# A change to a kernel

A Trainium2 kernel in raw Bass. Each change is traced through the code before it is run; then its result is given, and at the end why.

## The inputs

From the reference program:

~~~python
D_MODEL = 1024
BATCH = 1
SEQ = 256
DEPTH = 2
N_A_LAYERS = DEPTH // 2
N_B_LAYERS = DEPTH - N_A_LAYERS
RET_HEADS = 4
RET_QK_DIM = D_MODEL // RET_HEADS
RET_V_DIM = 2 * RET_QK_DIM
RET_CHUNK = 128
RET_THETA = 10000.0
RET_IN_WIDTH = 2 * RET_HEADS * RET_QK_DIM + 2 * RET_HEADS * RET_V_DIM
DIFF_HEADS = 8
DIFF_HEAD_DIM = D_MODEL // (2 * DIFF_HEADS)
DIFF_V_DIM = 2 * DIFF_HEAD_DIM
ROPE_THETA = 500000.0
ROPE_DIM = DIFF_HEAD_DIM // 4
Q_BLOCK = 128
PEER_HEADS = 8
PEER_N_KEYS = 128
PEER_N_EXPERTS = PEER_N_KEYS * PEER_N_KEYS
PEER_KEY_DIM = 256
PEER_TOPK = 16
PEER_CHUNK = 128
DN_ALPHA = (2 * DEPTH) ** 0.25
DN_BETA = (8 * DEPTH) ** -0.25
LN_EPS = 1e-5
DEPTH_2 = 1
CHUNK = 64
D_A = D_MODEL // 2
N_A = 64
H_A = D_A // N_A
LORA_W = max(32, int(round(1.8 * D_A ** 0.5 / 32)) * 32)
LORA_A = max(32, int(round(1.8 * D_A ** 0.5 / 32)) * 32)
LORA_G = max(32, int(round(0.6 * D_A ** 0.8 / 32)) * 32)
LNX_EPS = 64e-5
D_B = D_MODEL // 2
HD_B = 64
def setup_inputs(seed=0):
    out = dict(first_inputs(seed))
    for name, value in second_inputs(seed + 1).items():
        if name != "x":
            out[name + "_2"] = value
    return out
def setup_inputs(seed=0):
    import zlib
    import numpy as np
    out = dict(_drawn_inputs(seed))
    spreads = {}
    factors = {'diff_subln_g': 6.605,
     'rwkv_w_up_2': 8.0,
     'rwkv_a0_2': 5.395,
     'rwkv_k_k_2': 4.751,
     'rwkv_k_a_2': 3.59,
     'rwkv_lnx_g_2': 4.011,
     'rwkv_lnx_b_2': 8.0,
     'fox_q_norm_2': 7.01,
     'fox_k_norm_2': 7.829,
     'ffn2_norm_2': 3.04}
    for name, (base, spread) in spreads.items():
        noise = np.random.default_rng([zlib.crc32(name.encode()), seed]).standard_normal(out[name].shape)
        drawn = base * np.exp(spread * noise) if base else spread * noise
        out[name] = __import__('jax').numpy.asarray(drawn.astype(out[name].dtype))
    for name, factor in factors.items():
        out[name] = (out[name] * factor).astype(out[name].dtype)
    return out
~~~

## The kernel

This version passes the check below. Parts that the changes do not touch are left out, as marked.

~~~python
import math
from contextlib import ExitStack
import numpy as np
import concourse.bass as bass
from concourse import mybir
F32 = mybir.dt.float32
U32 = mybir.dt.uint32
FR = mybir.dt.float32r
ALU = mybir.AluOpType
ACT = mybir.ActivationFunctionType
AX = mybir.AxisListType.X
T = 256
DM = 1024
UNIT = 1024
NR = 6
NH = 4
ALPHA = 4.0 ** 0.25
LN_EPS = 1e-5
# ... lines 19 to 34 left out
NCOL = _n
# ... lines 36 to 43 left out
NCON = _n
# ... lines 45 to 48 left out
    def add(name, idx, by="V"):
# ... lines 50 to 65 left out
    for half in range(2):
# ... lines 67 to 96 left out
TILE = {(name, idx): i for i, (name, idx, _) in enumerate(TILES)}
SPLIT = [i for i, (_, _, by) in enumerate(TILES) if by]
NTH = {i: m for m, i in enumerate(SPLIT)}
class Signal:
    def __init__(self, sem):
        self.sem, self.n, self.value = sem, 0, {}
    def done(self, ins, *name):
        ins.then_inc(self.sem, 1)
        self.n += 1
        if name:
            self.value[name] = self.n
    def also(self, *name):
        self.value[name] = self.n
# ... lines 110 to 117 left out
def as32(ap):
    return ap.bitcast(F32)
def program(nc, A, out):
    ctx = ExitStack()
    with ctx:
        def sb(name, n):
            return ctx.enter_context(nc.sbuf_tensor(name, [128, n], F32))
        def sem(name):
# ... lines 126 to 132 left out
        W, WF = both("W", 32768)
        ring, low_part = zip(*[both(f"ring{i}", UNIT) for i in range(NR)])
        hi = [sbr(f"hi{i}", UNIT) for i in range(NH)]
        xTt, xTr = both("xT", 4096)
        xt = sb("x", 2048)
        oht, ohr = both("oht", 2048)
        gbt = xTt[:, 0:2048]
        con = sb("con", NCON)
        col = sb("col", NCOL)
# ... lines 142 to 147 stand in the diff
        def C(name, w=None):
            return con[:, CON[name]:CON[name] + (w or CONW[name])]
        ident = C("ident")
# ... lines 151 to 153 left out
        def prow(r, n):
            return A["prow"][r:r + 1, 0:n].broadcast_to([128, n])
# ... lines 156 to 165 left out
            def parts(self, chunks, at=None):
                if at is not None:
                    self.top = at
                self.top = o = -(-self.top // 128) * 128
                self(chunks * 512)
                return WF[:, o:o + chunks * 512].rearrange("p (c t) -> p c t", c=chunks)
        mm = Signal(sem("s_matmul"))
        hid = Signal(sem("s_hi"))
        lo_v = Signal(sem("s_lo_vector"))
        lo_p = Signal(sem("s_lo_gpsimd"))
        act = Signal(sem("s_scalar"))
        dve = Signal(sem("s_vector"))
        pool = Signal(sem("s_gpsimd"))
        s_arrive = [sem(f"s_weight{i}") for i in range(NR)]
        s_keys = sem("s_keys")
        s_first = sem("s_first")
        s_aside = sem("s_aside")
        s_out = sem("s_out")
        load_sem = {}
        counting = [True]
        def at(signal, *name):
            return signal.sem, 0 if counting[0] else signal.value[name]
        def low(i):
            return at(lo_p if TILES[i][2] == "P" else lo_v, i)
        def arrived(i):
            return s_arrive[i % NR], 16 * (i // NR + 1)
        def loaded(name):
            return load_sem.get(name) or (s_out, 0)
        bank_of, held, before, emptied = {}, [None] * 8, {}, {}
        def ps(*name):
            return psum[bank_of[name]]
        def empties(signal, *name):
            emptied[name] = (signal.sem, signal.n)
# ... lines 199 to 223 left out
        D_lamt, D_lp, D_ls = a_(256), a_(128), a_(128)
# ... lines 225 to 230 left out
        for tt in range(2):
# ... lines 232 to 237 left out
        D_names = ("diff_q", "kv_k", "kv_v")
        a_ = Area()
        F_xs = a_(2048).rearrange("p (a d) -> p a d", a=2)
        F_hid = a_.parts(22)
        F_t1, F_t2, F_t3 = ([oht[:, o:o + 256], oht[:, o + 256:o + 512]] for o in (512, 1024, 1536))
        M_xs = F_xs
# ... lines 244 to 282 left out
        rs_mv = sm[:, 0:4].rearrange("p (a s) -> p a s", a=2)
        rs_st = sm[:, 4:28].rearrange("p (a h s) -> p a h s", a=2, h=2)
# ... lines 285 to 290 stand in the diff
            return z[:, g * 512:g * 512 + 512]
        def h2(z, g):
# ... lines 293 to 305 left out
        def j2(z):
            return z.rearrange("p (j t) -> p j t", j=2)
        def tok3(z, tt, c):
            return z[:, tt, c * 128:c * 128 + 128]
# ... lines 310 to 324 left out
        def tensor_program(pe):
            turn = {}
            def bank(*name, among=tuple(range(8))):
                k = turn.get(among, 0)
                turn[among] = k + 1
                b = among[k % len(among)]
                bank_of[name], before[name] = b, held[b]
                held[b] = name
                if before[name] is not None and not counting[0]:
# ... lines 334 to 347 stand in the diff
                    n = NTH[i] % NH
                    o = b[:, j * 256:j * 256 + 256]
                    pe.wait_ge(*low(i))
                    for k in range(8):
                        if first and j == 0 and k % 2 == 0:
                            pe.wait_ge(*at(dve, stage, "Tl", k))
                        h, l = hi[n][:, k * 128:k * 128 + 128], low_part[i % NR][:, k * 128:k * 128 + 128]
                        pe.matmul(o, h, xT[:, k, 0:256], start=k == 0, stop=False)
                        pe.matmul(o, h, xT[:, k, 256:512], start=False, stop=False)
                        ins = pe.matmul(o, l, xT[:, k, 0:256], start=False, stop=k == 7)
                    mm.done(ins, "eaten", i)
                    if j == 1:
                        mm.also(*name)
                    if behind is not None:
                        behind(j)
            def mat_n(tiles, stage, *name, among=tuple(range(8)), first=False):
                bs = [bank(*name, tt, among=among) for tt in range(2)]
                for q, i in enumerate(tiles):
                    n = NTH[i] % NH
                    pe.wait_ge(*low(i))
                    if first:
                        pe.wait_ge(*at(dve, stage, "Tl", 2 * q))
                    for k in range(2):
                        for tt in range(2):
                            kk = q * 2 + k
                            xh = xT[:, kk, tt * 128:tt * 128 + 128]
                            xl = xT[:, kk, 256 + tt * 128:256 + tt * 128 + 128]
                            h, l = hi[n][:, k * 512:k * 512 + 512], low_part[i % NR][:, k * 512:k * 512 + 512]
                            pe.matmul(bs[tt], xh, h, start=kk == 0, stop=False)
                            pe.matmul(bs[tt], xh, l, start=False, stop=False)
                            ins = pe.matmul(bs[tt], xl, h, start=False, stop=kk == 7)
                    mm.done(ins, "eaten", i)
                    if q < 3:
                        yield
                mm.also(*name)
            def row_part(b, v, i, q, first, last):
                n, tt, nh = NTH[i] % NH, q // 2, q % 2
# ... lines 385 to 392 left out
            def mat_out_steps(name, tiles, lhs, ready, among=tuple(range(8)), ahead=None, fine=False):
                bs = [bank(name, k, among=among) for k in range(4)]
# ... lines 395 to 409 left out
                    mm.done(ins, "eaten", tiles[k])
# ... lines 411 to 419 left out
                                mm.done(ins, "eaten", tiles[k])
                        mm.done(ins, name, "out", q)
                    mm.also("eaten", tiles[-1])
                mm.also(name, "out")
            def retention():
# ... lines 425 to 454 left out
                        parts(("ret", 3), lambda tt, c: R_yn[tt][:, c * 128:c * 128 + 128], 4)
# ... lines 456 to 464 stand in the diff
                pe.wait_ge(s_keys, 32 * (l + 1))
# ... lines 466 to 481 left out
                for i in range(0, 128, 2):
# ... lines 483 to 490 left out
                    mat_t([TILE["peer_u", l * 128 + i + j] for j in range(2)], None, "peer_u", l, i, among=B7,
                          behind=(lambda j: gate(g + j)) if 0 <= g < 64 else None)
                mat_out(("peer_v", l), [TILE["peer_v", l * 128 + i] for i in range(128)], lambda k: P_prep[:, k % 4, :],
# ... lines 494 to 503 stand in the diff
                    parts(name, lambda tt, c: tok3(D_nat[z], tt, c), nb * 4 + 4, among=LO4, first=nb * 4)
# ... lines 505 to 521 left out
                def outputs(tt, u, h):
# ... lines 523 to 525 left out
                    pe.wait_ge(*at(act, "diff_p", 2, h // 4, tt))
# ... lines 527 to 541 left out
                            scores(*w)
                def out_ahead(k):
# ... lines 544 to 550 stand in the diff
                turned(1, 0)
                def tiles_b():
# ... lines 553 to 561 left out
                output = mat_out_steps("diff_out", [TILE["diff_out", i] for i in range(8)], lambda k: D_oT[:, k, :],
                                       lambda k: [at(dve, "diff_oT", "Tl", k)] if k % 2 == 0 else [], among=HI4, ahead=out_ahead)
                def tiles_c():
# ... lines 565 to 569 left out
                    for _ in range(4):
                        next(output)
                        yield
                rounds(1, tiles_c())
# ... lines 574 to 586 stand in the diff
                    for j in range(4):
                        ins = pe.matmul(b[:, j * 128:j * 128 + 128], lhs(g * 4 + j), rhs(g * 4 + j), start=True, stop=True)
                    mm.done(ins, *name)
                def shift(i):
# ... lines 591 to 603 left out
                pe.wait_ge(*loaded("lora"))
# ... lines 605 to 801 left out
                bs = [bank("rw_out", q, among=RW) for q in range(2)]
# ... lines 803 to 824 left out
                def mixed(nh):
                    pe.wait_ge(*at(dve, "mixed", nh))
# ... lines 827 to 838 left out
        def scalar_program(a):
            todo = [0]
            def step(*args, name=(), **kw):
                a.wait_ge(act.sem, act.n)
                act.done(a.activation(*args, **kw), *name)
            def split(i):
                while todo[0] < len(SPLIT) and SPLIT[todo[0]] <= i:
                    m, j = todo[0], SPLIT[todo[0]]
                    a.wait_ge(*arrived(j))
                    if m >= NH:
                        a.wait_ge(*at(mm, "eaten", SPLIT[m - NH]))
                    hid.done(a.activation(hi[m % NH][:, :], ring[j % NR][:, :], ACT.Copy), j)
                    todo[0] += 1
            def parts(stage, nchunk, dst, gain=None, first=0):
                for c in range(first, nchunk, 2):
                    pv = j2(ps(stage, "T", c))
                    a.wait_ge(*at(mm, stage, "T", c))
                    if gain is None:
                        act.done(a.activation(dst[:, c:c + 2, 0:256], pv, ACT.Copy), stage, "Th", c)
                    else:
# ... lines 859 to 864 stand in the diff
                    act.done(a.activation(dst[:, c:c + 2, :], j2(ps(stage, "T", c)), ACT.Copy), stage, "Tn", c)
                    empties(act, stage, "T", c)
            def rms(stage, xs, after):
                for k in range(4):
                    tt, half = k // 2, slice(k % 2 * 512, k % 2 * 512 + 512)
                    a.wait_ge(*at(dve, *after, k))
                    act.done(a.activation(xs[:, tt, half], x[:, tt, half], ACT.Square, accum_out=rs_q[:, tt, k % 2:k % 2 + 1]),
                             "squares", stage, tt)
            def retention():
# ... lines 874 to 894 left out
                for i in range(16):
                    split(TILE["ret_out", i] + 2)
# ... lines 897 to 903 stand in the diff
                    for g in range(4):
# ... lines 905 to 907 left out
                def gelu(i):
                    a.wait_ge(*at(mm, "peer_u", l, i))
                    b = ps("peer_u", l, i)
# ... lines 911 to 913 left out
                def prep(k):
# ... lines 915 to 918 left out
                    if k >= 4:
                        a.wait_ge(*at(mm, "eaten", TILE["peer_v", l * 128 + k - 4]))
# ... lines 921 to 942 left out
            def softmax(name, s, p, kw, mx, ss):
                a.wait_ge(*at(dve, "max", *name))
                for m in range(2):
# ... lines 946 to 952 stand in the diff
                    for j in range(4):
                        split(TILE[D_names[z], nb * 4 + j] + 2)
                        if j < 3:
                            yield
                    for tt in range(2):
                        a.wait_ge(*at(mm, "diff_p", z, nb))
                        act.done(a.activation(D_nat[z][:, tt, nb * 512:nb * 512 + 512], ps("diff_p", z, nb, tt), ACT.Copy),
                                 "diff_p", z, nb, tt)
# ... lines 961 to 1027 left out
                    act.done(a.activation(F_t3[i % 2], ps("ffn", n, i)[:, 0:256], ACT.Silu), "silu", n, i)
# ... lines 1029 to 1042 left out
                        act.done(a.activation(M_P[:, p0 + j, :], ps("shift", i)[:, j * 256:j * 256 + 256], ACT.Identity,
                                              scale=pc("omu", p0 + j)), "shift", i)
# ... lines 1045 to 1138 left out
                    act.done(a.activation(dst[:, 2:4, :], j2(ps(name, "T", 2)), ACT.Copy, scale=pc(gain)), name, "Tn", 2)
# ... lines 1140 to 1233 left out
        def vector_program(v):
            todo = [0]
            def step(fn, *args, name=()):
                if dve.n:
                    v.wait_ge(dve.sem, dve.n)
                dve.done(fn(*args), *name)
            def tt_(out, a, b, op, name=()):
                step(v.tensor_tensor, out, a, b, op, name=name)
            def ts_(out, a, s1, s2, op0, op1=None, name=()):
                if s2 is None:
                    step(v.tensor_scalar, out, a, s1, None, op0, name=name)
                else:
                    step(v.tensor_scalar, out, a, s1, s2, op0, op1, name=name)
            def stt_(out, a, s, b, op0, op1, name=()):
                step(v.scalar_tensor_tensor, out, a, s, b, op0, op1, name=name)
# ... lines 1249 to 1257 left out
            def parts(stage, nchunk, dst, gain=None, first=0):
                for c in range(first, nchunk, 2):
                    pv = j2(ps(stage, "T", c))
                    v.wait_ge(*at(act, stage, "Th", c))
                    if gain is None:
                        tt_(dst[:, c:c + 2, 256:512], pv, as32(dst[:, c:c + 2, 0:256]), ALU.subtract, name=(stage, "Tl", c))
                    else:
                        for j in range(2):
                            stt_(dst[:, c + j, 256:512], pv[:, j, :], gain(c + j), as32(dst[:, c + j, 0:256]),
                                 ALU.mult, ALU.subtract, name=(stage, "Tl", c))
                    empties(dve, stage, "T", c)
            def natural(stage, nchunk, dst, first=0):
                for c in range(first, nchunk, 4):
                    v.wait_ge(*at(mm, stage, "T", c))
                    step(v.tensor_copy, dst[:, c:c + 2, :], j2(ps(stage, "T", c)), name=(stage, "Tn", c))
                    empties(dve, stage, "T", c)
# ... lines 1274 to 1280 stand in the diff
                        v.wait_ge(*at(mm, src, "out", tt * 2 + nh))
                        stt_(xv, xv, ALPHA, ps(src, tt * 2 + nh), ALU.mult, ALU.add)
                        empties(dve, src, tt * 2 + nh)
                        step(v.bn_stats, rs_st[:, tt, nh, :], xv)
                    step(v.bn_aggr, rs_mv[:, tt, :], rs_st[:, tt, :, :].rearrange("p h s -> p (h s)"))
                    ts_(rs_r[:, tt:tt + 1], rs_mv[:, tt, 1:2], 1.0, LN_EPS, ALU.mult, ALU.add, name=("var", "ln", l, i, tt))
                v.wait_ge(*loaded(("gb", l, i)))
                for tt in range(2):
                    stt_(x[:, tt, :], x[:, tt, :], rs_mv[:, tt, 0:1], gbt[:, 0:1024], ALU.subtract, ALU.mult)
                    if tt and between is not None:
                        between()
                    v.wait_ge(*at(pool, "rsqrt", "ln", l, i, tt))
                    for half in range(2):
                        xv, bv = x[:, tt, half * 512:half * 512 + 512], gbt[:, 1024 + half * 512:1536 + half * 512]
                        stt_(xv, xv, rs_r[:, tt:tt + 1], bv, ALU.mult, ALU.add, name=("norm", l, i, tt * 2 + half))
                dve.also("norm", l, i)
            def mean_square(stage, tt):
                v.wait_ge(*at(act, "squares", stage, tt))
                tt_(rs_s[:, tt:tt + 1], rs_q[:, tt, 0:1], rs_q[:, tt, 1:2], ALU.add)
                ts_(rs_r[:, tt:tt + 1], rs_s[:, tt:tt + 1], 1.0 / DM, RMS_EPS, ALU.mult, ALU.add, name=("var", "rms", stage, tt))
            def scaled(stage, xs, tt):
                v.wait_ge(*at(pool, "rsqrt", "rms", stage, tt))
# ... lines 1303 to 1305 left out
            def rms(stage, xs, added):
# ... lines 1307 to 1313 left out
            def ffn_added(n):
                def added(k):
                    xv = x[:, k // 2, k % 2 * 512:k % 2 * 512 + 512]
# ... lines 1317 to 1322 left out
            def mixer_added(k):
                xv = x[:, k // 2, k % 2 * 512:k % 2 * 512 + 512]
# ... lines 1325 to 1328 left out
            def retention():
                parts("x0", 8, xT)
                for h in range(4):
                    for z in range(2):
# ... lines 1333 to 1336 left out
                        v.wait_ge(*loaded("tables"))
# ... lines 1338 to 1361 left out
                        tt_(R_yn[tt], R_yn[tt], R_sg[tt], ALU.mult, name=("ret_yn", h))
                for i in range(15):
# ... lines 1364 to 1370 stand in the diff
                    v.wait_ge(*at(mm, "peer_pick", l, tt))
                    b = ps("peer_pick", l, tt)
# ... lines 1373 to 1375 left out
                for tt in range(2):
# ... lines 1377 to 1419 left out
                    tt_(P_picks[tt][2].rearrange("p (h k) -> p h k", h=8), e3, b3(P_rinv, [128, 8, 16], 2), ALU.mult,
# ... lines 1421 to 1427 stand in the diff
                        v.wait_ge(*at(mm, "peer_q", l, i - 1))
                        step(v.tensor_copy, P_qT[:, i - 1:i + 1, :], j2(ps("peer_q", l, i - 1)), name=("peer_q", l, i - 1))
                        empties(dve, "peer_q", l, i - 1)
# ... lines 1431 to 1446 left out
                def weigh(i):
                    v.wait_ge(*at(act, "gelu", l, i))
                    wi = W[:, i * 256:i * 256 + 512]
                    step(v.tensor_tensor, wi, wi, ps("peer_u", l, i), ALU.mult, name=("gelu", l, i))
                    empties(dve, "peer_u", l, i)
                def prep(k):
# ... lines 1453 to 1458 stand in the diff
                v.wait_ge(*at(act, "ones", l))
# ... lines 1460 to 1474 left out
                for k in range(127):
                    if k < 126:
# ... lines 1477 to 1483 stand in the diff
                    scaled(("ffn", 1), F_xs, 0)
                    mean_square(("ffn", 1), 1)
                    scaled(("ffn", 1), F_xs, 1)
            def softmax_in(name, pt, s, kw, mask, mx):
                v.wait_ge(*at(mm, *name))
                tt_(s[:, :, 0:kw], pt.rearrange("p (m k) -> p m k", m=2)[:, :, 0:kw], b3(mask, [128, 2, kw], 1), ALU.add)
# ... lines 1490 to 1496 stand in the diff
                tt_(lp, lv[:, :, 0, :], lv[:, :, 1, :], ALU.mult)
# ... lines 1498 to 1502 left out
                def tiles(z, nb, js):
# ... lines 1504 to 1507 left out
                def rope(z, nb):
                    w = D_nat[z][:, :, nb * 512:nb * 512 + 512].rearrange("p a (h d) -> p a h d", h=8)
                    x1, x2 = w[:, :, :, 0:8], w[:, :, :, 8:16]
                    v.wait_ge(*at(act, "diff_p", z, nb, 1))
# ... lines 1512 to 1522 left out
                def weights(tt, u, h):
                    s, p, a2, aT, mx, ss = D_hd[tt, u]
                    kw = 128 * (tt + 1)
                    v.wait_ge(*at(act, "exp", "diff", tt, h))
# ... lines 1527 to 1539 left out
                def norm(nb):
# ... lines 1541 to 1568 left out
                def tiles_c():
# ... lines 1570 to 1575 left out
                    for i in range(4):
                        split(TILE["diff_out", i] + 2)
                        yield
                rounds(1, tiles_c())
                norm(1)
# ... lines 1581 to 1587 stand in the diff
                parts(("ffn", n), 8, xT, lambda c: pc(f"ffn{n}", c))
                def cut(i):
# ... lines 1590 to 1598 left out
                    tt_(F_t2[u], ps("ffn", n, i)[:, 256:512], F_t3[u], ALU.mult, name=("gated_h", n, i))
# ... lines 1600 to 1603 left out
            def mixer():
# ... lines 1605 to 1635 left out
                        stt_(own, ps("shift", i)[:, j * 256:j * 256 + 255], pc("mu", p0 + j), own, ALU.mult, ALU.add, name=("shift", i))
# ... lines 1637 to 1654 left out
                    ts_(dst[:, 0:2, :], j2(ps(name, "T", 0)), pc(gain), None, ALU.mult, name=(name, "Tn", 0))
# ... lines 1656 to 1688 left out
                        stt_(c4(M_kn)[:, c + j, :], k_[:, c + j, :], pc("kk", c + j), ps("kk_all", c)[:, j * 256:j * 256 + 256],
                             ALU.mult, ALU.mult)
# ... lines 1691 to 1877 left out
                def mixed(k):
                    tt, nh = k // 2, k % 2 * 512
# ... lines 1880 to 1903 left out
            v.wait_ge(*loaded("final"))
            for tt in range(2):
                v.wait_ge(*at(pool, "rsqrt", "rms", "last", tt))
                for half in range(2):
                    xv, gv = x[:, tt, half * 512:half * 512 + 512], gbt[:, half * 512:half * 512 + 512]
# ... lines 1909 to 1911 left out
        def gpsimd_program(p):
            todo = [0]
            def load(name, pairs, first=()):
                if name not in load_sem:
                    load_sem[name] = (sem(f"s_load{len(load_sem)}"), 16 * len(pairs))
                for w in first:
                    p.wait_ge(*w)
                for o, a in pairs:
# ... lines 1920 to 1926 stand in the diff
                    if TILES[j][2] == "P":
                        p.wait_ge(*at(hid, j))
                        lo_p.done(p.tensor_tensor(low_part[j % NR][:, :], ring[j % NR][:, :], as32(hi[m % NH][:, :]), ALU.subtract), j)
                    todo[0] += 1
            def power(v, *name):
                mh = C("mhalf", 1)
                shape = list(v.shape)
                p.wait_ge(*at(dve, "var", *name))
                pool.done(p.tensor_tensor(v, v, mh.broadcast_to(shape) if len(shape) == 2 else b3(mh, shape, 1), ALU.pow),
                          "rsqrt", *name)
# ... lines 1937 to 1964 stand in the diff
            roots("rms", "mix")
            load("lora", [(M_upt[0:64, :], A["wup"]), (M_gpt[0:96, :], A["gup"])])
            load("fox", [(M_wf, A["in_f"])])
            load("masks", [(M_mkp, A["mtab"])])
            p.wait_ge(*at(dve, "mix", "Tl", 6))
# ... lines 1970 to 1979 left out
        def sync_program(sp):
            n = CONW["ident"]
            def aside(quarter):
                tt, half = quarter // 2, slice(quarter % 2 * 512, quarter % 2 * 512 + 512)
                return out[tt * 128:tt * 128 + 128, half], x[:, tt, half]
            sp.dma_start(con[:, 0:n], A["con"][:, 0:n]).then_inc(s_first, 16)
            for tt in range(2):
                sp.dma_start(x[:, tt, :], A["x"][tt * 128:tt * 128 + 128, :]).then_inc(s_first, 16)
            for i, (name, idx, _) in enumerate(TILES):
                if i >= NR:
                    j = i - NR
                    sp.wait_ge(*at(mm, "eaten", j))
                sp.dma_start(ring[i % NR][:, :], A[name][idx]).then_inc(s_arrive[i % NR], 16)
                if name == "in_fox" and idx < 4:
                    sp.wait_ge(*at(dve, "ffn", 1))
# ... lines 1995 to 1999 left out
                if name == "peer_q" and idx % 16 == 6:
                    l = idx // 16
                    sp.wait_ge(*at(mm, "eaten", TILE[("diff_out", 7) if l else ("ret_out", 15)]))
                    for j in range(2):
                        sp.dma_start(P_keys[:, j * UNIT:j * UNIT + UNIT], A["peer_k"][l * 2 + j]).then_inc(s_keys, 16)
# ... lines 2005 to 2028 left out
def constants():
    f = np.float32
    con = np.zeros((128, NCON), f)
# ... lines 2032 to 2047 left out
def tables():
# ... lines 2049 to 2063 left out
    rtab = np.concatenate([cos, sin, sin, cos] + ms, 1).astype(f)
# ... lines 2065 to 2074 left out
    mtab = np.concatenate([(o[:, :64] | o[:, 64:]).astype(f) for o in out[:1] * 2 + out[1:2] * 2 + out[2:]], 1)
    return rtab, mtab
def layout(v):
    f = np.float32
    con, ang, r2 = constants()
# ... lines 2080 to 2083 left out
    rtab, mtab = tables()
    w = v["ret_w_in"][0]
    qk, vg = [], []
# ... lines 2087 to 2092 stand in the diff
            prow[(l * 2 + i) * 2] = v["ln_g"][l, i]
            prow[(l * 2 + i) * 2 + 1] = v["ln_b"][l, i]
    prow[8] = v["final_norm_2"]
    prow[9, :256] = v["diff_lambda"][0].reshape(256)
    pcol = np.zeros((128, NCOL), f)
# ... lines 2098 to 2107 left out
    for name, key in (("w0", "rwkv_w0_2"), ("a0", "rwkv_a0_2"), ("kk", "rwkv_k_k_2"), ("ka", "rwkv_k_a_2"),
                      ("rk", "rwkv_r_k_2"), ("lg", "rwkv_lnx_g_2"), ("lb", "rwkv_lnx_b_2")):
# ... lines 2110 to 2112 left out
    for name, key in (("fq", "fox_q_norm_2"), ("fk", "fox_k_norm_2")):
# ... lines 2114 to 2118 left out
    shift = np.concatenate([tiles_t(win[:, :1536]), tiles_t(lo)])
# ... lines 2120 to 2122 left out
        selr[h, h] = 1.0
    def w13(a, b):
# ... lines 2125 to 2131 stand in the diff
        "peer_u": np.concatenate([tiles_t(v["peer_u"][l].T)
                                  for l in range(2)]),
        "peer_v": np.concatenate([tiles_o(v["peer_v"][l]) for l in range(2)]),
        "kv_k": tiles_n(v["kv_w"][:, :1024]), "kv_v": tiles_n(v["kv_w"][:, 1024:]),
        "diff_q": tiles_n(v["diff_w_q"][0]), "diff_out": tiles_o(v["diff_w_out"][0]),
# ... lines 2137 to 2156 left out
~~~

## The check

Each version is built for the chip and then run in the instruction-level simulator with its race detector on. The run must end, and the outputs must be finite and agree with the reference within bounds. A version can fail by a data race, a semaphore race, a deadlock, NaN or inf, wrong values, a read of memory that it has not written, or a refusal by the build. The simulator fills memory that was never written with NaN and refuses most reads of bytes that still belong to an earlier tile. The race detector takes semaphore waits and drains, with what follows from them, as order. Queue order serves between TensorE's matmuls and transposes, except in the row-tile case below; on another engine it does not order a compute instruction's write after an earlier compute instruction's read, whatever the distance. It also counts as data races, when nothing orders them, two engines on one PSUM bank and 32-partition quadrant, reads included; two matmuls from different row tiles of one tiling mode into one bank and quadrant; and two Pool instructions in which different Q7 cores both read or both write the same 16 partitions, the cores being counted from each operand's start partition. A wait on an engine's compute instruction covers its earlier compute instructions. Most reads of SBUF or PSUM bytes last written under another tensor's name are refused, padding included.

## Change 1, to the kernel above

~~~diff
--- before.py
+++ after.py
@@ -142,6 +142,7 @@
         sm = sb("small", 128)[:, :]
         selT = sb("selT", 768)
         fzt = sb("fzt", 256)
+        norm_cols = fzt[:, 0:64]
         xT = xTr[:, :].rearrange("p (c t) -> p c t", c=8)
         x = xt[:, :].rearrange("p (a d) -> p a d", a=2)
         psum = [ctx.enter_context(nc.psum_tensor(f"ps{i}", [128, 512], F32))[:, :] for i in range(8)]
@@ -285,6 +286,17 @@
         rs_r = sm[:, 30:32]
         rs_s = sm[:, 32:34]
         rs_q = sm[:, 36:40].rearrange("p (a h) -> p a h", a=2)
+        rs_m = sm[:, 34:36]
+        L_whole = W[:, 32768 - 2048:32768].rearrange("p (c t) -> p c t", c=8)
+        gb_aside = oht[:, :]
+        NEXT = {(0, 0): ("peer", 0), (0, 1): "diff", (1, 0): ("peer", 1)}
+        NORM_OF = {stage: li for li, stage in NEXT.items()}
+        BY_VECTOR = (0, 6)
+        def norm_gain(l, i, c):
+            o = (l * 2 + i) * 16 + c
+            return norm_cols[:, o:o + 1]
+        def norm_bias(l, i, c):
+            return norm_gain(l, i, c + 8)
         def c4(z):
             return z.rearrange("p (c t) -> p c t", c=4)
         def g4(z, g):
@@ -334,14 +346,70 @@
                     pe.wait_ge(*emptied[before[name]])
                 return psum[b]
             def parts(stage, src, nchunk, among=tuple(range(8)), first=0, ready=None):
-                for c in range(first, nchunk, 2):
-                    b = bank(stage, "T", c, among=among)
-                    if ready is not None:
-                        pe.wait_ge(*ready(c))
-                    for j in range(2):
+                if ready is None:
+                    for c in range(first, nchunk, 2):
+                        b = bank(stage, "T", c, among=among)
+                        for j in range(2):
+                            for tt in range(2):
+                                ins = pe.transpose(b[:, j * 256 + tt * 128:j * 256 + tt * 128 + 128], src(tt, c + j), ident)
+                        mm.done(ins, stage, "T", c)
+                    return
+                bs = {c: bank(stage, "T", c, among=among) for c in range(first, nchunk, 2)}
+                for tt in range(2):
+                    for c, b in bs.items():
+                        if c % 4 == 0:
+                            pe.wait_ge(*ready(tt, c // 4))
+                        for j in range(2):
+                            ins = pe.transpose(b[:, j * 256 + tt * 128:j * 256 + tt * 128 + 128], src(tt, c + j), ident)
+                        if tt:
+                            mm.done(ins, stage, "T", c)
+            def low_x(stage, c):
+                return at(dve if c in BY_VECTOR else pool, stage, "Tl", c)
+            def mat_t_new(tiles, stage, *name):
+                b = bank(*name)
+                n = [NTH[i] % NH for i in tiles]
+                for i in tiles:
+                    pe.wait_ge(*low(i))
+                for k in range(8):
+                    if k % 2 == 0:
+                        pe.wait_ge(*at(act, stage, "Th", k))
+                    for j, i in enumerate(tiles):
+                        o = b[:, j * 256:j * 256 + 256]
+                        pe.matmul(o, hi[n[j]][:, k * 128:k * 128 + 128], xT[:, k, 0:256], start=k + j == 0, stop=False,
+                                  skip_group_check=True)
+                        pe.matmul(o, low_part[i % NR][:, k * 128:k * 128 + 128], xT[:, k, 0:256], start=False, stop=False,
+                                  skip_group_check=True)
+                for k in range(8):
+                    pe.wait_ge(*low_x(stage, k))
+                    for j, i in enumerate(tiles):
+                        ins = pe.matmul(b[:, j * 256:j * 256 + 256], hi[n[j]][:, k * 128:k * 128 + 128], xT[:, k, 256:512],
+                                        start=False, stop=k == 7, skip_group_check=True)
+                        if k == 7:
+                            mm.done(ins, "eaten", i)
+                mm.also(*name)
+            def mat_n_new(tiles, stage, *name, among):
+                bs = [bank(*name, tt, among=among) for tt in range(2)]
+                def with_low(q):
+                    n = NTH[tiles[q]] % NH
+                    for kk in range(q * 2, q * 2 + 2):
+                        pe.wait_ge(*low_x(stage, kk))
                         for tt in range(2):
-                            ins = pe.transpose(b[:, j * 256 + tt * 128:j * 256 + tt * 128 + 128], src(tt, c + j), ident)
-                    mm.done(ins, stage, "T", c)
+                            ins = pe.matmul(bs[tt], xT[:, kk, 256 + tt * 128:256 + tt * 128 + 128],
+                                            hi[n][:, kk % 2 * 512:kk % 2 * 512 + 512], start=False, stop=kk == 7)
+                    mm.done(ins, "eaten", tiles[q])
+                for q, i in enumerate(tiles):
+                    n = NTH[i] % NH
+                    pe.wait_ge(*low(i))
+                    pe.wait_ge(*at(act, stage, "Th", 2 * q))
+                    for kk in range(q * 2, q * 2 + 2):
+                        for tt in range(2):
+                            xh = xT[:, kk, tt * 128:tt * 128 + 128]
+                            pe.matmul(bs[tt], xh, hi[n][:, kk % 2 * 512:kk % 2 * 512 + 512], start=kk == 0, stop=False)
+                            pe.matmul(bs[tt], xh, low_part[i % NR][:, kk % 2 * 512:kk % 2 * 512 + 512], start=False, stop=False)
+                    if q:
+                        with_low(q - 1)
+                with_low(3)
+                mm.also(*name)
             def mat_t(tiles, stage, *name, among=tuple(range(8)), first=False, behind=None):
                 b = bank(*name, among=among)
                 for j, i in enumerate(tiles):
@@ -456,9 +524,10 @@
                 mat_out("ret_out", [TILE["ret_out", i] for i in range(16)], lambda k: R_ygT[:, k, :],
                         lambda k: [at(dve, ("ret", k // 4), "Tl", 2)] if k % 4 == 0 else [], ahead=last_head)
             def peer(l):
-                parts(("peer", l), lambda tt, c: tok3(x, tt, c), 8, ready=lambda c: at(dve, "norm", l, 0, 3 if c else 2))
-                for i in range(0, 16, 2):
-                    mat_t([TILE["peer_q", l * 16 + i + j] for j in range(2)], ("peer", l), "peer_q", l, i, first=i == 0)
+                parts(("peer", l), lambda tt, c: tok3(x, tt, c), 8, ready=lambda tt, half: at(act, "normed", l, 0, tt, half))
+                mat_t_new([TILE["peer_q", l * 16 + j] for j in range(2)], ("peer", l), "peer_q", l, 0)
+                for i in range(2, 16, 2):
+                    mat_t([TILE["peer_q", l * 16 + i + j] for j in range(2)], ("peer", l), "peer_q", l, i)
                 B7 = tuple(range(7))
                 mm.done(pe.matmul(bank("peer_iota", l, among=(7,))[:, 0:128], ident, iota, start=True, stop=True), "peer_iota", l)
                 pe.wait_ge(*at(dve, "peer_q", l, 14))
@@ -494,10 +563,9 @@
                         lambda k: [at(dve, "prep", l, k)])
             def diff():
                 HI4, LO4 = (4, 5, 6, 7), (0, 1, 2, 3)
-                parts("diff", lambda tt, c: tok3(x, tt, c), 8, ready=lambda c: at(dve, "norm", 0, 1, 3 if c else 2))
+                parts("diff", lambda tt, c: tok3(x, tt, c), 8, ready=lambda tt, half: at(act, "normed", 0, 1, tt, half))
                 def group(z, nb):
-                    yield from mat_n([TILE[D_names[z], nb * 4 + j] for j in range(4)], "diff", "diff_p", z, nb,
-                                     first=z + nb == 0, among=HI4)
+                    yield from mat_n([TILE[D_names[z], nb * 4 + j] for j in range(4)], "diff", "diff_p", z, nb, among=HI4)
                 def turned(z, nb):
                     name = ("diff_q", "diff_k")[z]
                     pe.wait_ge(*at(dve, "diff_rope", z, nb))
@@ -544,7 +612,8 @@
                     if k == 4:
                         pe.wait_ge(*at(dve, "diff_norm", 1))
                         parts("diff_oT", lambda tt, c: tok3(D_o, tt, c), 8, among=LO4, first=4)
-                for z in range(3):
+                mat_n_new([TILE["diff_q", j] for j in range(4)], "diff", "diff_p", 0, 0, among=HI4)
+                for z in range(1, 3):
                     for _ in group(z, 0):
                         pass
                 turned(0, 0)
@@ -574,13 +643,14 @@
                 for _ in output:
                     pass
             def ffn(n):
-                parts(("ffn", n), lambda tt, c: tok3(F_xs, tt, c), 8, ready=lambda c: at(dve, "rms", ("ffn", n), 1, c // 4))
+                parts(("ffn", n), lambda tt, c: tok3(F_xs, tt, c), 8, among=tuple(range(8)) if n == 1 else (4, 5, 6, 7),
+                      ready=lambda tt, half: at(dve, "rms", ("ffn", n), tt, half))
                 for i in range(22):
                     mat_t([TILE[f"f{n}_13", 2 * i + j] for j in range(2)], ("ffn", n), "ffn", n, i, first=i == 0)
                 mat_out(("ffn_out", n), [TILE[f"f{n}_2", i] for i in range(22)], lambda k: F_hid[:, k, :],
                         lambda k: [at(dve, "hidden", n, k)])
             def mixer():
-                parts("mix", lambda tt, c: tok3(M_xs, tt, c), 8, ready=lambda c: at(dve, "rms", "mix", 1, c // 4))
+                parts("mix", lambda tt, c: tok3(M_xs, tt, c), 8, ready=lambda tt, half: at(dve, "rms", "mix", tt, half))
                 RW, FX, LATE = (0, 1, 2, 3), (4, 5, 6, 7), (4, 5, 6, 7)
                 def prod(name, lhs, rhs, g):
                     b = bank(*name, among=RW)
@@ -859,6 +929,20 @@
                         for j in range(2):
                             act.done(a.activation(dst[:, c + j, 0:256], pv[:, j, :], ACT.Identity, scale=gain(c + j)),
                                      stage, "Th", c)
+            def normed(l, i):
+                for tt in range(2):
+                    a.wait_ge(*at(pool, "shift", l, i, tt))
+                    for half in range(2):
+                        xv = x[:, tt, half * 512:half * 512 + 512]
+                        act.done(a.activation(xv, xv, ACT.Identity, scale=rs_r[:, tt:tt + 1], bias=rs_m[:, tt:tt + 1]),
+                                 "normed", l, i, tt, half)
+                a.wait_ge(*loaded("norm_cols"))
+                stage = NEXT[l, i]
+                for c in range(0, 8, 2):
+                    a.wait_ge(*at(mm, stage, "T", c))
+                    for j in range(2):
+                        act.done(a.activation(xT[:, c + j, 0:256], j2(ps(stage, "T", c))[:, j, :], ACT.Identity,
+                                              scale=norm_gain(l, i, c + j), bias=norm_bias(l, i, c + j)), stage, "Th", c)
             def natural(stage, nchunk, dst, first=0):
                 for c in range(first + 2, nchunk, 4):
                     a.wait_ge(*at(mm, stage, "T", c))
@@ -897,7 +981,7 @@
                     if i == 3:
                         parts(("ret", 3), 4, R_ygT[:, 12:16, :])
             def peer(l):
-                parts(("peer", l), 8, xT)
+                normed(l, 0)
                 for i in range(16):
                     split(TILE["peer_q", l * 16 + i] + 2)
                 for tt in range(2):
@@ -946,7 +1030,7 @@
                     act.done(a.activation(p[:, m, 0:kw], s[:, m, 0:kw], ACT.Exp, bias=mx[:, m:m + 1], scale=0.125,
                                           accum_out=ss[:, m:m + 1]), "exp", *name)
             def diff():
-                parts("diff", 8, xT)
+                normed(0, 1)
                 a.wait_ge(*at(dve, "lam_in"))
                 act.done(a.activation(D_ls[:, 2:4], D_ls[:, 0:2], ACT.Exp), "lam")
                 def group(z, nb):
@@ -1274,7 +1358,32 @@
             def rsqrt(outp, inp, scale, eps, *name):
                 ts_(outp, inp, scale, eps, ALU.mult, ALU.add, name=("var", *name))
                 v.wait_ge(*at(pool, "rsqrt", *name))
+            def low_parts(l, i):
+                stage = NEXT[l, i]
+                v.wait_ge(*loaded("norm_cols"))
+                for c in range(0, 8, 2):
+                    v.wait_ge(*at(act, stage, "Th", c))
+                    for j in range(2):
+                        ts_(L_whole[:, c + j, :], j2(ps(stage, "T", c))[:, j, :], norm_gain(l, i, c + j), norm_bias(l, i, c + j),
+                            ALU.mult, ALU.add, name=(stage, "whole", c + j))
+                    if c in BY_VECTOR:
+                        tt_(xT[:, c, 256:512], L_whole[:, c, :], as32(xT[:, c, 0:256]), ALU.subtract, name=(stage, "Tl", c))
+                for c in range(0, 8, 2):
+                    empties(dve, stage, "T", c)
+            def layer_norm_start(src, l, i):
+                if (l, i) != (0, 0):
+                    v.wait_ge(*at(pool, "natural", *((0, 0), (0, 1), (1, 0))[l * 2 + i - 1]))
+                for tt in range(2):
+                    for nh in range(2):
+                        xv = x[:, tt, nh * 512:nh * 512 + 512]
+                        v.wait_ge(*at(mm, src, "out", tt * 2 + nh))
+                        stt_(xv, xv, ALPHA, ps(src, tt * 2 + nh), ALU.mult, ALU.add)
+                        empties(dve, src, tt * 2 + nh)
+                        step(v.bn_stats, rs_st[:, tt, nh, :], xv)
+                    step(v.bn_aggr, rs_mv[:, tt, :], rs_st[:, tt, :, :].rearrange("p h s -> p (h s)"))
+                    ts_(rs_r[:, tt:tt + 1], rs_mv[:, tt, 1:2], 1.0, LN_EPS, ALU.mult, ALU.add, name=("var", "ln", l, i, tt))
             def layer_norm(src, l, i, between=None):
+                v.wait_ge(*at(pool, "natural", 1, 0))
                 for tt in range(2):
                     for nh in range(2):
                         xv = x[:, tt, nh * 512:nh * 512 + 512]
@@ -1364,7 +1473,7 @@
                     split(TILE["ret_out", i] + 2)
                     if i == 3:
                         parts(("ret", 3), 4, R_ygT[:, 12:16, :])
-                layer_norm("ret_out", 0, 0)
+                layer_norm_start("ret_out", 0, 0)
                 split(TILE["peer_q", 1])
             def topk(l):
                 def picked(tt):
@@ -1421,7 +1530,7 @@
                         name=("picks", l, tt))
                 picked(1)
             def peer(l):
-                parts(("peer", l), 8, xT)
+                low_parts(l, 0)
                 for i in range(16):
                     split(TILE["peer_q", l * 16 + i] + 2)
                     if i % 2:
@@ -1453,6 +1562,7 @@
                     v.wait_ge(*at(act, "prep", l, k))
                     hi_part = P_prep[:, k % 4, :]
                     dve.done(v.tensor_tensor(hi_part[:, 256:512], Wv[:, k, :], as32(hi_part[:, 0:256]), ALU.subtract), "prep", l, k)
+                v.wait_ge(*at(pool, "natural", l, 0))
                 one_hots(0)
                 one_hots(1)
                 step(v.memset, W[:, P_ONES[-1][1] * 256:], 1.0)
@@ -1477,7 +1587,7 @@
                         prep(k + 2)
                     split(TILE["peer_v", l * 128 + k] + 2)
                 if l == 0:
-                    layer_norm(("peer_v", l), l, 1)
+                    layer_norm_start(("peer_v", l), l, 1)
                     split(TILE["diff_q", 1])
                 else:
                     layer_norm(("peer_v", l), l, 1, between=lambda: mean_square(("ffn", 1), 0))
@@ -1490,7 +1600,7 @@
                 empties(dve, *name)
                 red_(mx, s[:, :, 0:kw], ALU.max)
             def diff():
-                parts("diff", 8, xT)
+                low_parts(0, 1)
                 v.wait_ge(*loaded("diff"))
                 lv = D_lamt.rearrange("p (a b n) -> p a b n", a=2, b=2)
                 lp = D_lp.rearrange("p (a n) -> p a n", a=2)
@@ -1581,7 +1691,7 @@
                 parts("diff_oT", 8, D_oT, lambda c: pc("dsub"), first=4)
                 for i in range(4, 7):
                     split(TILE["diff_out", i] + 2)
-                layer_norm("diff_out", 1, 0)
+                layer_norm_start("diff_out", 1, 0)
                 split(TILE["peer_q", 17])
             def ffn(n):
                 split(TILE[f"f{n}_13", 1])
@@ -1920,7 +2030,8 @@
                     p.dma_start(o, a).then_inc(load_sem[name][0], 16)
             def gains(l, i, *after):
                 r = (l * 2 + i) * 2
-                load(("gb", l, i), [(gbt[:, 0:1024], prow(r, 1024)), (gbt[:, 1024:2048], prow(r + 1, 1024))], [at(*after)])
+                to = gb_aside if (l, i) in NEXT else gbt
+                load(("gb", l, i), [(to[:, 0:1024], prow(r, 1024)), (to[:, 1024:2048], prow(r + 1, 1024))], [at(*after)])
             def split(i):
                 while todo[0] < len(SPLIT) and SPLIT[todo[0]] <= i:
                     m, j = todo[0], SPLIT[todo[0]]
@@ -1937,28 +2048,60 @@
             def roots(*name):
                 for tt in range(2):
                     power(rs_r[:, tt:tt + 1], *name, tt)
+            def norm_roots(l, i):
+                for tt in range(2):
+                    power(rs_r[:, tt:tt + 1], "ln", l, i, tt)
+                    p.wait_ge(pool.sem, pool.n)
+                    pool.done(p.tensor_scalar(rs_m[:, tt:tt + 1], rs_mv[:, tt, 0:1], rs_r[:, tt:tt + 1], -1.0, ALU.mult, ALU.mult),
+                              "shift", l, i, tt)
+            def low_parts(l, i):
+                stage = NEXT[l, i]
+                for c in range(8):
+                    if c not in BY_VECTOR:
+                        p.wait_ge(*at(act, stage, "Th", c // 2 * 2))
+                        p.wait_ge(*at(dve, stage, "whole", c))
+                        pool.done(p.tensor_tensor(xT[:, c, 256:512], L_whole[:, c, :], as32(xT[:, c, 0:256]), ALU.subtract),
+                                  stage, "Tl", c)
+            def natural(l, i):
+                p.wait_ge(*at(mm, NEXT[l, i], "T", 6))
+                p.wait_ge(*loaded(("gb", l, i)))
+                for o, op in ((0, ALU.mult), (1024, ALU.add)):
+                    for tt in range(2):
+                        if o:
+                            p.wait_ge(pool.sem, pool.n)
+                        pool.done(p.tensor_tensor(x[:, tt, :], x[:, tt, :], gb_aside[:, o:o + 1024], op), "natural", l, i)
             def peer(l):
+                low_parts(l, 0)
+                natural(l, 0)
                 for i in range(128):
                     split(TILE["peer_u", l * 128 + i] + 2)
-                gains(l, 1, mm, "peer_u", l, 126)
+                if l:
+                    gains(l, 1, mm, "peer_u", l, 126)
                 split(TILE["peer_v", l * 128 + 127] + 1)
-                roots("ln", l, 1)
+                if l:
+                    roots("ln", l, 1)
+                else:
+                    norm_roots(0, 1)
             n = CONW["ident"]
             load("first", [(con[:, n:], A["con"][:, n:]), (col[:, :], A["pcol"])])
             load("tables", [(tabs, A["rtab"])])
+            load("norm_cols", [(norm_cols, A["ncol"])])
             p.wait_ge(*loaded("first"))
             for h in range(4):
                 power(R_rr, "ret", h)
             gains(0, 0, act, "ret_g", 3, 1)
             split(TILE["peer_q", 0])
-            roots("ln", 0, 0)
+            norm_roots(0, 0)
             peer(0)
-            load("diff", [(D_lamt, prow(9, 256))], [at(dve, "norm", 0, 1)])
+            low_parts(0, 1)
+            load("diff", [(D_lamt, prow(9, 256))], [at(mm, "diff", "T", 6)])
+            gains(0, 1, mm, "diff", "T", 6)
+            natural(0, 1)
             power(D_rr[0], "diff", 0)
-            gains(1, 0, mm, "diff_p", 2, 1)
+            gains(1, 0, pool, "natural", 0, 1)
             power(D_rr[1], "diff", 1)
             split(TILE["peer_q", 16])
-            roots("ln", 1, 0)
+            norm_roots(1, 0)
             peer(1)
             roots("rms", ("ffn", 1))
             split(TILE["in_shift", 2 * SHIFT[0]])
@@ -2087,6 +2230,7 @@
     for h in range(4):
         qk += [tiles_t(w[:, h * 256:h * 256 + 256]), tiles_t(w[:, 1024 + h * 256:1280 + h * 256])]
         vg += [tiles_n(w[:, 2048 + h * 512:2560 + h * 512]), tiles_n(w[:, 4096 + h * 512:4608 + h * 512])]
+    ncol = np.concatenate([v[key][l, i].reshape(8, 128).T for l in range(2) for i in range(2) for key in ("ln_g", "ln_b")], 1).astype(f)
     prow = np.zeros((10, 1024), f)
     for l in range(2):
         for i in range(2):
@@ -2125,7 +2269,7 @@
         c = np.stack([a.reshape(1024, 22, 128), b.reshape(1024, 22, 128)], 2).reshape(1024, 5632)
         return tiles_t(c)
     return {
-        "con": con, "rtab": rtab, "mtab": mtab, "prow": prow, "pcol": pcol, "x": v["x"][0],
+        "con": con, "rtab": rtab, "mtab": mtab, "ncol": ncol, "prow": prow, "pcol": pcol, "x": v["x"][0],
         "ret_qk": np.concatenate(qk), "ret_vg": np.concatenate(vg), "ret_out": tiles_o(v["ret_w_out"][0]),
         "peer_q": np.concatenate([tiles_t(v["peer_w_q"][l]) for l in range(2)]),
         "peer_k": v["peer_subkeys"].reshape(2, 2, 8, 128, 128).transpose(0, 1, 4, 2, 3).reshape(4, 128, UNIT),
~~~

### Trace

**Step 1, the hunks in order.**
- `norm_cols` names columns 0:64 of `fzt`.
- New views: `rs_m` = `sm` 34:36, `L_whole` = W columns 30720:32768, and `gb_aside` = all 2048 columns of `oht`. New tables and gain/bias helpers.
- PE `parts` with `ready` now takes four banks first, then loops tt outside c. `mat_t_new` and `mat_n_new` are added.
- PE peer, diff, ffn and mixer use the new ready lambdas. ffn other than n=1 takes banks 4 to 7.
- Scalar: `normed` replaces `parts` in peer and diff.
- Vector: `low_parts` and `layer_norm_start` are added, with waits on pool "natural".
- Pool: `gains` target, `norm_roots`, `low_parts`, `natural`, a "norm_cols" load, and moved loads.
- Host: `ncol` is added.

**Step 2, statistics.** `layer_norm_start` writes `rs_mv`, then `rs_r` under ("var","ln",l,i,tt). Pool `power` waits on that name, so `rs_mv` is visible too. `p.wait_ge(pool.sem, pool.n)` separates the pow from the `rs_m` product, a [128,1] tensor_scalar on SBUF, mean × rstd × -1. Scalar waits on "shift" and computes x·rstd − mean·rstd. While tt=0 is normalised, Vector works on x[:,1] only. Could the next norm overwrite `rs_r` or `rs_m` early? Scalar's reads precede "normed", then the PE transposes, then pool "natural", on which the next start waits. Ordered for (0,1) and (1,0); (1,1) has `v.wait_ge(*at(pool, "natural", 1, 0))`.

**Step 3, transposes.** At tt=0, c=0 waits for normed half 0, c=2 reuses it (chunks 2 and 3 lie in columns 256:512), and c=4 waits for half 1. tt=1 repeats this and signals T at c=0,2,4,6. Four distinct banks are taken. Each earlier holder is emptied by Vector or Scalar work that does not await these transposes, for instance `empties(dve, src, ...)`. No cycle appears.

**Step 4, high and low parts.** For c=0 Scalar writes `xT[:,0,0:256]` and `xT[:,1,0:256]`. The name ("Th",0) keeps the second count. Vector waits on it before reading that bank, while Scalar has gone to another bank, so no bank is shared at once. Vector writes `L_whole` chunks 0 and 1 and subtracts chunk 0. Pool waits on "whole" 1 and Th 0 for chunk 1. The last trip gives chunk 6 to Vector and 7 to Pool. `low_x` maps exactly {0,6} to dve and the rest to pool. Banks are released only after all four reads. PE reuses the first T bank later, at peer_q 8, after that count, and Vector does not wait on PE inside the loop.

**Step 5, `mat_t_new` flags.** Does the j=1 half accumulate on stale data? Only k=0, j=0 has `start=k + j == 0`. The Trainium skill's PSUM page says the first matmul's flag clears the written bits of the whole 2 KiB bank in the quadrants written, and a later matmul overwrites where a bit is clear. Columns 256:512 are therefore overwritten first, then summed. The products hi·xh, lo·xh and hi·xl are all present. Later `mat_t` calls without `first` rely on PE having waited for all eight low parts, which it did. Whether the builder takes `skip_group_check` is not printed in surviving code.

**Step 6, `mat_n_new`.** q=0: hi and lo with xh for kk=0,1. q=1: kk=2,3, then `with_low(0)`. q=3: kk=6,7, then `with_low(2)`, `with_low(3)` with stop at kk=7. Each tt has its own bank, started once. Could the delayed "eaten" starve tile slots? Tiles 0 to 3 occupy four different `hi` slots, and tile 4 needs tile 0, eaten in q=1. Tiles 2 and 3 need only Scalar and Vector splits that follow `normed` and `low_parts`. These need T, signalled before. Vector's wait for "diff" is fed by Pool after `low_parts(0,1)` and T 6. No cycle.

**Step 7, x in place.** Pool `natural` waits for T 6, so PE has read x and Scalar's writes precede that. Multiplies come first, then `if o: p.wait_ge(pool.sem, pool.n)` before each add. x becomes normal·g + b, and the next residual waits on it. Old readers of ("norm",0,0), ("norm",0,1) and ("norm",1,0) in printed lines are all replaced.

**Step 8, `oht`.** `one_hots` overwrite it, and `v.wait_ge(*at(pool, "natural", l, 0))` stands before them. gains(0,1) waits for ("diff","T",6), behind all peer-0 matmuls and, through var and normed, behind Vector and Scalar work. gains(1,0) waits for Pool's own natural(0,1). Whether retention, top-k or diff temporaries use `oht` is in omitted lines; `gains(0,0)` after ret_g 3,1 depends on that.

**Step 9, `L_whole`.** Could the key DMA hit it? P_keys is issued after the ring wait for the tile six earlier, peer_q 0, whose "eaten" follows every `low_x` wait. Even an overlapping P_keys is ordered. P_qT and D_nat writes follow matmuls with the same cover. Before the write, W's matmul readers are finished and Vector's `step` waits for its own earlier count. D_lamt is an exception, its load issued behind Pool's `low_parts(0,1)` and the wait on T 6; its address is not shown.

**Step 10, xT and gains columns.** gb(1,1) still goes to `gbt`, inside xT, after peer_u 126. Pool's accesses to xT are covered because PE waited on pool Tl. `ncol` holds eight [128,8] groups, 64 columns; offset 16(l·2+i)+c with bias at +8 matches the order g, b. Every reader waits on `loaded("norm_cols")`. Earlier users of `fzt` and `sm` 34:36 are not printed.

**Step 11, ffn and mixer.** `("rms", stage, tt, half)` was read with tt=1 before; `scaled` takes tt, though its name line is omitted. Banks 4 to 7 are claimed through the `emptied` waits, whichever mixer product held them.

**Step 12, weighing.** No printed line yields a fault. The riskiest new access is the gain DMA into `oht` with Pool's read of it. The wait on "natural" before `one_hots` closes its visible side, leaving hidden aliases as the residual risk. The forecast is a pass.

Verdict before the run: it passes the check (chance of passing: 75 in 100).

### Result

The version passed the check. It also gave the right result on a Trainium2 chip.

## Why change 1 passed

A near version failed with a data race:

~~~text
PsumBankConflict: PSUM bank conflict (core 0): DVE READ(ps4) and the earlier Activation READ(ps4) both use PSUM bank 4, partitions 0-31, and nothing orders them: the earlier instruction is Activation instruction #100 and engine DVE is only synchronized with Activation instructions through #97.
Prior Instruction I-2712 : ACT Activation out=[dt.float32r@xT_r_56_set+512:[[4096, 128], [1, 256]]] in=[dt.float32@ps4_set+256:[[512, 128], [1, 256]], dt.float32@fzt_set+9:[[256, 128], [1, 1]], dt.float32@fzt_set+1:[[256, 128], [1, 1]], 0] func=ActivationFunctionType.Identity  update:S[s_scalar]++1
[cut]
~~~

From that version to this one:

~~~diff
--- before.py
+++ after.py
@@ -1363,10 +1363,9 @@
                 v.wait_ge(*loaded("norm_cols"))
                 for c in range(0, 8, 2):
-                    v.wait_ge(*at(mm, stage, "T", c))
+                    v.wait_ge(*at(act, stage, "Th", c))
                     for j in range(2):
                         ts_(L_whole[:, c + j, :], j2(ps(stage, "T", c))[:, j, :], norm_gain(l, i, c + j), norm_bias(l, i, c + j),
                             ALU.mult, ALU.add, name=(stage, "whole", c + j))
                     if c in BY_VECTOR:
-                        v.wait_ge(*at(act, stage, "Th", c))
                         tt_(xT[:, c, 256:512], L_whole[:, c, :], as32(xT[:, c, 0:256]), ALU.subtract, name=(stage, "Tl", c))
                 for c in range(0, 8, 2):
~~~

The easiest place to break is the pair of readers on each transpose bank. In `normed`, Scalar reads both halves of `ps(stage, "T", c)` to form the high parts. In Vector's `low_parts`, `ts_` reads the same bank to form `L_whole`. The deciding rule, from the PSUM skill page and the message alike, is that two engines may not be on one bank and 32-partition quadrant unordered, reads included.

Here `v.wait_ge(*at(act, stage, "Th", c))` stands before both `ts_` reads. "Th" is recorded after each of the two activations and keeps the later count, so Vector enters only when Scalar is done with that bank; Scalar then reads the bank of c+2.

The near version waited there only for `at(mm, stage, "T", c)`, which released both engines together. Its Th wait came after the reads, and only for `BY_VECTOR` chunks. The message shows the result: a Vector read of ps4 against Activation #100, with Vector synchronized only through #97. The Activation reads `ps4_set+256` with `fzt_set+1` and `fzt_set+9`, which is the gain and bias of chunk 1, layer (0, 0), the second activation of c=0. Matmul order is not lost by the move, since Scalar itself waits for "T" before its reads. The skill page gives this collision as a hardware error with wrong read data; the near version on a chip is not run.

The trace in hindsight. The forecast was right. Step 4 decided it: the Th name keeps the second count, and Vector waits on it before reading the bank. Step 12 named the gain DMA into `oht` as the riskiest access, while the near run puts the shared bank of step 4 there. The pass settles for the checker the doubts left on omitted lines: `skip_group_check` in step 5, aliases of `oht` in step 8, the address of `D_lamt` in step 9, earlier users of `fzt` and `sm` 34:36 in step 10, and the names in `scaled` in step 11. The right result on the chip is a separate run.

To carry over. When a second engine is given its own read of a PSUM bank and 32-partition quadrant that another engine also reads, check that the two reads are ordered: where it reads second, that a wait before its first read covers the other reader's last access, not only the matmul or transpose that filled the bank.
